# A change to a kernel

A Trainium2 kernel in raw Bass. Each change is traced through the code before it is run; then its result is given, and at the end why.

## The inputs

From the reference program:

~~~python
D_MODEL = 1024
BATCH = 1
SEQ = 512
DEPTH = 1
POOL_WINDOWS = (2, 4, 8, 16)
POOL_GROUPS = len(POOL_WINDOWS)
POOL_GROUP_DIM = D_MODEL // 16
POOL_WIDTH = POOL_GROUPS * POOL_GROUP_DIM
ATTN_PATTERNS = ((128, 1), (512, 4), (2048, 16))
N_ATTN_GROUPS = len(ATTN_PATTERNS)
HEAD_DIM = 64
HEADS_PER_GROUP = 4
N_ATTN_HEADS = N_ATTN_GROUPS * HEADS_PER_GROUP
ATTN_WIDTH = N_ATTN_HEADS * HEAD_DIM
ATTN_OUT_WIDTH = HEADS_PER_GROUP * HEAD_DIM
ROPE_THETA = 10000.0
BLOCK = 128
N_BRANCHES = 2
IN_WIDTH = POOL_WIDTH + 3 * ATTN_WIDTH + N_BRANCHES * D_MODEL
D_FF = ((8 * D_MODEL // 3 + 255) // 256) * 256
N_MOD = 9
EPS = 1e-6
DEPTH_2 = 2
N_MIXERS = 2
N_CONV_LAYERS = (DEPTH_2 + N_MIXERS - 1) // N_MIXERS
N_ATTN_LAYERS = DEPTH_2 // N_MIXERS
CONV_WIDTH = 3
N_HEADS = 16
KV_LATENT = 128
N_IDX_HEADS = 8
IDX_DIM = 64
TOPK_MAX = 256
Q_BLOCK = 128
ATTN_IN_WIDTH = N_HEADS * KV_LATENT + KV_LATENT + N_IDX_HEADS * IDX_DIM + IDX_DIM + N_IDX_HEADS
N_BUCKETS = 32
def setup_inputs(seed=0):
    out = dict(first_inputs(seed))
    for name, value in second_inputs(seed + 1).items():
        if name != "x":
            out[name + "_2"] = value
    return out
def setup_inputs(seed=0):
    import zlib
    import numpy as np
    out = dict(_drawn_inputs(seed))
    spreads = {}
    factors = {'g_norm_ffn1': 4.297,
     'g_norm_mix': 4.205,
     'pool_scale': 2.729,
     'g_norm_ffn2': 4.483,
     'kv_norm_g_2': 8.0,
     'kidx_ln_g_2': 8.0,
     'kidx_ln_b_2': 8.0,
     'router_bg_2': 6.78,
     'router_be_2': 8.0}
    for name, (base, spread) in spreads.items():
        noise = np.random.default_rng([zlib.crc32(name.encode()), seed]).standard_normal(out[name].shape)
        drawn = base * np.exp(spread * noise) if base else spread * noise
        out[name] = __import__('jax').numpy.asarray(drawn.astype(out[name].dtype))
    for name, factor in factors.items():
        out[name] = (out[name] * factor).astype(out[name].dtype)
    return out
~~~

## The kernel

This version passes the check below. Parts that the changes do not touch are left out, as marked.

~~~python
from contextlib import ExitStack
import numpy as np
import concourse.bass as bass
from concourse import mybir
F32 = mybir.dt.float32
I32 = mybir.dt.int32
U32 = mybir.dt.uint32
F32R = mybir.dt.float32r
ALU = mybir.AluOpType
ACT = mybir.ActivationFunctionType
AXX = mybir.AxisListType.X
P = 128
SEQ = 512
D = 1024
# ... lines 15 to 31 left out
HEADS2 = 16
# ... lines 33 to 37 left out
D_EXP = 256
# ... lines 39 to 43 left out
CHUNK = 2048
WBUF = 3
# ... lines 46 to 50 left out
PC = {}
# ... lines 52 to 57 left out
CC = {}
# ... lines 59 to 65 left out
def constants():
# ... lines 67 to 89 left out
    for tile in range(2):
        for half in range(2):
            w = 2 ** (1 + 2 * tile + half)
            at = CC["recip"] + tile * SEQ
            c[64 * half:64 * half + 64, at:at + SEQ] = (np.float32(1) / np.minimum(t + 1, w).astype(np.float32))[None]
# ... lines 95 to 105 left out
        self.eng, self.sem, self.n = eng, sem, 0
# ... lines 107 to 111 left out
def build(nc, A, out):
    with ExitStack() as ctx:
# ... lines 114 to 116 left out
        def sem(name):
            if name not in _sems:
                _sems[name] = ctx.enter_context(nc.semaphore(name))
            return _sems[name]
# ... lines 121 to 147 left out
        with nc.sbuf_tensor("arena", [P, 28544], F32) as arena, nc.sbuf_tensor("ring", [P, RING, CHUNK], F32) as ring:
            pass
        parts = sb("parts", [P, 28544], F32R)
# ... lines 151 to 154 left out
        before = keep[:, CC["before"]:CC["before"] + P]
# ... lines 156 to 159 left out
        def area(at, *shape):
            n = int(np.prod(shape))
            assert at + n <= 28544, (at, shape)
            v = arena[:, at:at + n]
# ... lines 164 to 168 left out
        def rounded(at, a, b):
            assert at + a * b <= 28544
            return parts[:, at:at + a * b].rearrange("p (a b) -> p a b", a=a)
        def col(name, i=0):
            return par[:, PC[name] + i:PC[name] + i + 1]
        spread = nc.dram_tensor("bias_spread", [P, HEADS2, 640], F32, kind="Internal").ap()
        scratch = nc.dram_tensor("bias_rows", [HEADS2, 640], F32, kind="Internal").ap()
        lnrows = nc.dram_tensor("ln_rows", [8, D], F32, kind="Internal").ap()
        xtok = area(0, TT, D)
        G = area(0, FT, SEQ)
        AC = area(11264, 2, 2, 256)
        UP = (rounded(12288, KT, SEQ), rounded(16384, KT, SEQ))
        UP_MIX = (rounded(4096, KT, SEQ), rounded(9728, KT, SEQ))
        WHI = rounded(20480, WBUF, CHUNK)
# ... lines 183 to 185 left out
        WHM = rounded(14432, 3, CHUNK)
        WHG = rounded(20576, 1, CHUNK)
# ... lines 188 to 218 left out
        XTH = rounded(0, TT, D)
        XTL = rounded(8192, TT, D)
        SEL32 = SEL.bitcast(F32)
        FIRST = rounded(4096, TT, PAIRS)
# ... lines 223 to 226 left out
        SWT = [rounded(8704 + SEQ * g if g < 7 else 20992, 1, SEQ)[:, 0] for g in range(8)]
        YSH = (rounded(12288, 8, 512), rounded(0, 8, 512))
        YSL = (rounded(16384, 8, 512), rounded(21504, 8, 512))
        BEFORE = rounded(21504, 1, P)[:, 0]
        ONES = rounded(21632, 1, P)[:, 0]
# ... lines 232 to 234 left out
        HM = area(23040, 2, 2 * WIN)
        LG = area(23296, TT, 72)
        RK = area(23600, 2048)
        EA = rounded(23600 + 1024, TT, 64)
        WH = rounded(25648, 2 * TT, 2)
        WROW = area(25664, 2, 512)
        WSLOT = area(26688, 24)
        REM = area(27392, MAX_ROUNDS * EXPERTS)
        startf = area(27904, EXPERTS)
        STI = arena[:, 27968:27968 + MAX_ROUNDS * EXPERTS].bitcast(I32)
        plan = arena[:, 28480:28485].bitcast(I32)
        Q2 = area(0, HEADS2, SEQ)
        TOE = area(8192, HEADS2, SEQ)
        CKV = area(16384, TT, LATENT)
        CKVT = area(16896, SEQ)
        SM = area(17408, 3, SEQ)
        QI = area(18944, 4, SEQ)
        KI = area(20992, TT, P)
        KIT = area(21504, SEQ)
# ... lines 254 to 261 stand in the diff
        W8 = area(26896, TT, 8)
        DS = area(26928, 512)
        ROW2 = area(27440, D)
        def grouped(tokens, t):
            return tokens[:, t].rearrange("p (k a) -> p k a", k=KT)
        def byrow(t):
            return HT[:, t].rearrange("p (a k) -> p k a", k=KT)
        def query_bank(h):
            return bank[2 + h] if h < 2 else bank[4 + h % 4]
        def probs(u):
            qb, h = u // HEADS2, u % HEADS2
# ... lines 273 to 278 stand in the diff
            return col(("ln1_", "ln2_")[j % 2] + which, 8 * (j // 2) + k)
        def tall(w, c0, n):
            return w[:, c0:c0 + n].rearrange("(k p) n -> p k n", p=P)
        def flat(w, k0, nk, c0, n):
            return w[k0 * P:(k0 + nk) * P, c0:c0 + n].rearrange("(k p) n -> p k n", p=P)
        stream_a, stream_b = [], []
        def ffn_at(i, c):
            return first[f"ffn{i}"] + (2 * c if i else (0 if c == 0 else 5 + 4 * (c - 1)))
        def ada_of(c):
            a = ADA_FIRST + (0 if c == 0 else 3 + 2 * (c - 1))
            return list(range(a, a + (3 if c in (0, 10) else 2)))
        first = {}
        def outs(stream, name, w, kts):
            first[name] = len(stream)
            n = 0
            for half in range(2):
                for k0 in range(0, kts, 4):
                    n += 1
                    nk = min(4, kts - k0)
                    stream.append((flat(w, k0, nk, 512 * half, 512), nk, 512, name + "_used", n))
# ... lines 299 to 330 left out
        outs(stream_a, "mix_out", A["w_out"], KT)
        ffn_stream(1)
        first["conv"] = len(stream_a)
        for j in range(4):
            for which, at in enumerate((1024, 2048, 0)):
                stream_a.append((tall(A["conv_w_in"], at + 256 * j, 256), KT, 256,
# ... lines 337 to 344 left out
        outs(stream_b, "dsa_out", A["attn_w_out"], HEADS2)
# ... lines 346 to 356 left out
        def slot_b(n):
            if n < 3:
                return n
            return 4 - n % 2 if n < first["dsa_out"] else (n - first["dsa_out"]) % RING
# ... lines 361 to 363 left out
        for which in "ab":
            for n, slot in enumerate(slots[which]):
                if which == "a" and n == first["branch"]:
                    held[0], held[1], held[4], held[5] = [("mix_tile", MIX + v) for v in (14, 16, 16, 16)]
                if which == "b" and n == first["dsa_out"]:
# ... lines 369 to 374 left out
        splits, split_at = [], {}
        for name, which, ns in [
# ... lines 377 to 380 left out
                ("mix_out", "a", range(first["mix_out"], first["mix_out"] + 4)),
                ("ffn1", "a", [ffn_at(1, c) + w for c in range(FT // 2) for w in range(2)]),
                ("ffn1_out", "a", range(first["ffn1_out"], first["ffn1_out"] + 12)),
                ("conv", "a", range(first["conv"], first["conv"] + 12)),
                ("conv_out", "a", range(first["conv_out"], first["conv_out"] + 4)),
                ("dsa_q", "b", range(3, 11)),
                ("dsa_out", "b", range(first["dsa_out"], first["dsa_out"] + 8))]:
            split_at[name] = len(splits)
            splits += [(which, n) for n in ns]
        tiles_at, n_ = {}, 0
        for name, m in (("ffn0", KT), ("ffn0_out", 2 * FT), ("mix", KT), ("mix_out", KT), ("ffn1", KT), ("ffn1_out", 2 * FT),
                        ("conv", KT), ("conv_out", KT), ("dsa_q", KT),
                        ("dsa_out", 2 * HEADS2)):
            tiles_at[name] = n_
            n_ += m
        def high(i):
            which, n = splits[i]
            _, nk, cols, _, _ = streams[which][n]
            buf = WHI[:, i % WBUF, 0:nk * cols]
            m, g = i - split_at["mix"], i - split_at["gates"]
            if 0 <= m < 9:
# ... lines 402 to 407 stand in the diff
        def high_free(i):
            g = i - split_at["gates"]
            if 0 <= g < 3:
                return ("mix_tile", MIX) if g else None
            if 0 <= i - split_at["mix"] < 3 or i == split_at["dsa_q"]:
                return None
            if i == split_at["dsa_q"] + 1:
                return ("kv_mm", 2)
            which, n = splits[i - (2 if 0 <= g < 8 or 0 <= i - split_at["dsa_q"] < 8 else WBUF)]
            return streams[which][n][3:]
        def both(i):
            buf, nk, cols = high(i)
            which, n = splits[i]
            low = ring_low[:, slots[which][n], 0:nk * cols]
            return [v.rearrange("p (k n) -> p k n", k=nk) for v in (buf, low)]
        def wview(slot, nk, n):
            return ring[:, slot, 0:nk * n].rearrange("p (k n) -> p k n", k=nk)
        def chunk(which, n):
            _, nk, cols, _, _ = streams[which][n]
            return wview(slots[which][n], nk, cols)
        def landed(eng, which, n, more=0):
            eng.wait_ge(sem(f"w_{slots[which][n]}"), 16 * count[which][n] + more)
        ATT = dict(mm=16, s=16, max=16, e=16, ri=16, p=16, tp=8, pt=8, pv=16, y=8)
        OUTS = ("ffn0_out", "mix_out", "ffn1_out", "conv_out", "dsa_out")
# ... lines 432 to 436 left out
        def _(sp):
            def load(which, n):
                src, nk, cols, _, _ = streams[which][n]
                slot = slots[which][n]
                sp.dma_start(wview(slot, nk, cols), src).then_inc(sem(f"w_{slot}"), 16)
            def matrix(layer, j, e, q, s):
# ... lines 443 to 445 left out
                nk, cols = (KT, D_EXP) if j < 2 else (2, D)
                sp.wait_ge(sem(f"moe{layer}_{('ab', 'ab', 'y')[j]}"), q * 2 + (s - 1))
                rows = one.rearrange("a (p k) n -> p (a k) n", p=P)
                sp.dma_start(wview(slot, nk, cols), rows).then_inc(sem(f"w_m{layer}{slot}"), 16)
# ... lines 450 to 462 left out
            for layer in range(2):
                used = last_use["ab"[layer]]
                for slot in (0, 1, 3, 4, 2, 5):
# ... lines 466 to 469 left out
                    nk, cols = (KT, D_EXP) if j < 2 else (2, D)
                    one = A[w][layer, slot // 3]
                    rows = one.rearrange("(p k) n -> p k n", p=P)
                    sp.dma_start(wview(slot, nk, cols), rows).then_inc(sem(f"w_m{layer}{slot}"), 16)
# ... lines 474 to 502 left out
        def _(pool):
# ... lines 504 to 526 left out
            for name, dst in (("rot", rotm), ("mod4", mod4)):
                pool.dma_start(dst, A["consts"][:, CC[name]:CC[name] + P]).then_inc(mixc, 16)
# ... lines 529 to 561 left out
            for layer in range(2):
# ... lines 563 to 571 left out
                def window(e, s):
                    at = pool.value_load(STI[0:1, bass.ds(e, 1)] if not isinstance(e, int) else STI[0:1, e:e + 1],
                                         min_val=0, max_val=PAIRS)
                    pool.tensor_copy(XW[:, s], XST[:, :, bass.ds(at, WIN)]).then_inc(xw, 1)
# ... lines 576 to 594 left out
                if layer == 0:
# ... lines 596 to 601 left out
                    pool.dma_start(scratch, VB[0:HEADS2]).then_inc(sem("bias_dma"), 16)
# ... lines 603 to 605 left out
                    shifted = bass.AP(spread.tensor, P - 1, [[HEADS2 * 640 - 1, P], [640, HEADS2], [1, SEQ]])
# ... lines 607 to 617 left out
        def _(act):
# ... lines 619 to 622 left out
            def evac(dst, src, s):
                A_(dst, src, ACT.Copy).then_inc(sem(s), 1)
            act.wait_ge(sem("par"), 16)
            A_(csil[:], par[:, PC["c"]:PC["c"] + KT], ACT.Silu).then_inc(sem("csil"), 1)
            act.wait_ge(sem("x_in"), 16)
            for t in range(TT):
                st.did(A_(U[:, 2 * t:2 * t + 2], xtok[:, t].rearrange("p (a b) -> p a b", a=2), ACT.Square,
                          accum_out=small[:, 60 + t:61 + t]))
            for k in range(KT):
                act.wait_ge(sem("x_tp"), k + 1)
                evac(H[:, k], bank[k % 4][:], "x_h")
            def weights_high(i, j=None, more=0):
                which, n = splits[i]
                landed(act, which, n, more)
                if i >= WBUF and high_free(i):
                    s, v = high_free(i)
                    act.wait_ge(sem(s), v if j is None else j)
                buf, nk, cols = high(i)
                A_(buf, ring[:, slots[which][n], 0:nk * cols], ACT.Copy).then_inc(sem("w_high"), 1)
            def tile_high(dst, src):
                A_(dst, src, ACT.Copy).then_inc(sem("t_high"), 1)
# ... lines 644 to 650 stand in the diff
                            act.wait_ge(sem(name + "_used"), q - 1)
                        k0 = 4 * (q % (n // 2))
# ... lines 653 to 659 stand in the diff
                for k in tiles:
                    act.wait_ge(sem("h"), 8 * (i - 1) + k + 1)
                    A_(U[:, k], H[:, k], ACT.Square).then_inc(sem("squares"), 1)
            def norm(i, shift, split=False):
                if i == 0:
                    act.wait_ge(sem("pool_step"), 4)
                    st.wait()
                A_(small[:, 56:57], epsc[:, 0:1], ACT.Sqrt)
                if i:
                    squares(i, range(4, KT))
                    act.wait_ge(sem("sumsq"), i)
                A_(small[:, 48:52], bank[0][:, 0:4] if i else small[:, 60:64], ACT.Sqrt, scale=1.0 / D,
                   bias=epsc[:, 0:1]).then_inc(sem("root"), 1)
                if i == 0:
                    weights_high(0)
                    weights_high(1)
                if i == 1:
                    weights_high(split_at["mix"])
                for k in range(KT):
                    act.wait_ge(sem("normed"), 8 * i + k + 1)
                    if split:
                        A_(UP[0][:, k], U[:, k], ACT.Identity, bias=shift(k)).then_inc(sem("t_high"), 1)
                        continue
                    A_(U[:, k], U[:, k], ACT.Identity, bias=shift(k)).then_inc(sem("u"), 1)
                    if k:
                        act.wait_ge(sem("u"), k)
                        tile_high(UM[0][:, k - 1], U[:, k - 1])
                if i == 1:
                    act.wait_ge(sem("u"), KT)
                    tile_high(UM[0][:, KT - 1], U[:, KT - 1])
            def ffn(i):
                a, silu, base, s0 = sem("ffn_a"), sem("ffn_silu"), FT * i, split_at[f"ffn{i}"]
                def tile(j, r):
                    act.wait_ge(a, j + (base + 1))
                    dst = G[:, j] if isinstance(j, int) else G[:, bass.ds(j, 1)].rearrange("p a s -> p (a s)")
                    A_(dst, bank[2 * (r % 2)][:], ACT.Silu).then_inc(silu, 1)
                weights_high(s0 + 2)
                for j in range(2):
                    tile(j, j)
                weights_high(s0 + 3)
                with act.Fori(0, 3) as it:
                    for r in range(3):
                        more = it * (16 if i else 32)
                        weights_high(s0 + 4 + 2 * r, it * 6 + (base + 2 * r + 2), more)
                        for s in range(2):
                            tile(it * 6 + (2 + 2 * r + s), s)
                        weights_high(s0 + 5 + 2 * r, it * 6 + (base + 2 * r + 4), more)
                weights_high(s0 + 22)
# ... lines 708 to 713 left out
                out_high(f"ffn{i}_out", FT, lambda k: G[:, k], UP, ready, 1 + 2 * i)
# ... lines 715 to 789 left out
            weights_high(split_at["mix"] + 1)
            weights_high(split_at["mix"] + 2)
            for m in range(MIX):
# ... lines 793 to 805 left out
                if m % 2 and 5 <= m < 18:
                    weights_high(split_at["mix"] + (m + 1) // 2)
            weights_high(split_at["gates"] + 1)
# ... lines 809 to 825 left out
            def turned(p):
                act.wait_ge(sem("att_tp"), p + 1)
# ... lines 828 to 834 left out
            for p in range(1, 8):
# ... lines 836 to 839 left out
                if p < 7:
                    weights_high(split_at["gates"] + p + 1)
# ... lines 842 to 845 left out
            out_high("mix_out", KT, lambda k: MG[:, k], UP_MIX, lambda k: None, 2)
            weights_high(split_at["ffn1"])
            weights_high(split_at["ffn1"] + 1)
            norm(2, lambda k: mod[:, 48 + k:49 + k], True)
            ffn(1)
            for i in range(2):
                weights_high(split_at["conv"] + i)
            norm(3, lambda k: epsc[:, 2:3], True)
            weights_high(split_at["conv"] + 2)
# ... lines 855 to 861 left out
            for d in range(KT):
# ... lines 863 to 868 left out
                if d % 2:
                    for i in range(3 if d < 7 else 1):
                        weights_high(split_at["conv"] + 3 * (d // 2 + 1) + i)
            residual(7)
            out_high("conv_out", KT, lambda k: BC[:, k], UP, lambda k: conv_ready(k))
# ... lines 874 to 876 left out
            weights_high(split_at["dsa_q"])
# ... lines 878 to 880 left out
            for k in range(KT):
                tile_high(UQ[0][:, k], U[:, k])
            weights_high(split_at["dsa_q"] + 1)
            act.wait_ge(sem("var"), 1)
            A_(DS[:, 216:224], DS[:, 192:200], ACT.Sqrt).then_inc(sem("sdev"), 1)
            def query(h):
                act.wait_ge(sem("dsa_q"), h + 1)
                A_(Q2[:, h], query_bank(h)[:], ACT.Copy, scale=-LATENT ** -0.5).then_inc(sem("q2"), 1)
# ... lines 889 to 903 left out
            for h in range(2, HEADS2):
                if h % 2 == 0 and h < 14:
                    weights_high(split_at["dsa_q"] + h // 2 + 1)
                query(h)
            units = [(qb, h) for qb in range(TT) for h in range(HEADS2)]
            for i in range(len(units) + 3):
                if i < len(units):
                    n = (units[i][0] + 1) * P
                    act.wait_ge(sem("att_max"), ATT["max"] + i + 1)
                    A_(S2[:, i % 4, 0:n], S2[:, i % 4, 0:n], ACT.Exp, scale=-1.0, bias=DS[:, i:i + 1],
                       accum_out=DS[:, 64 + i:65 + i]).then_inc(sem("att_e"), 1)
                if 0 <= i - 1 < len(units):
                    u = i - 1
                    n = (units[u][0] + 1) * P
                    act.wait_ge(sem("att_ri"), ATT["ri"] + u + 1)
                    A_(S2[:, u % 4, 0:n], S2[:, u % 4, 0:n], ACT.Copy, scale=DS[:, 128 + u:129 + u])\
                        .then_inc(sem("att_p"), 1)
                if i >= 3:
                    u = i - 3
                    n = (units[u][0] + 1) * P
                    if u % 2 == 0:
                        act.wait_ge(sem("att_tp"), ATT["tp"] + u + 1)
                        if u >= 8:
# ... lines 927 to 934 stand in the diff
        @block.vector
        def _(dve):
            st = Steps(dve, sem("dve_step"))
            TSc, STT, TTn = nc.vector.tensor_scalar, nc.vector.scalar_tensor_tensor, nc.vector.tensor_tensor
            def seq(ins):
                st.did(ins)
                st.wait()
            dve.wait_ge(sem("par"), 16)
            dve.wait_ge(sem("csil"), 1)
            def ada(n, a, r, more=0, buf=AC):
                landed(dve, "a", n, more)
                if not isinstance(a, int) or a >= ADA_FIRST:
                    dve.wait_ge(sem("ada_mm"), a - 1)
                elif a >= 4:
                    dve.wait_ge(sem("ada_mm"), a - 3)
                w = chunk("a", n)
                for k in range(KT):
                    acc = buf[:, r % 2, k % 2]
# ... lines 953 to 960 left out
                TTn(buf[:, r % 2, 0], buf[:, r % 2, 0], buf[:, r % 2, 1], ALU.add).then_inc(sem("ada_step"), 1)
            def ada_mod(a, r, at=4):
                dve.wait_ge(sem("ada_mm"), a + 1)
                if isinstance(a, int):
                    dst, b = mod[:, 2 * a:2 * a + 2], par[:, PC["b_ada"] + 2 * a:PC["b_ada"] + 2 * a + 2]
                else:
                    dst, b = mod[:, bass.ds(a * 2, 2)], par[:, bass.ds(a * 2 + PC["b_ada"], 2)]
                TTn(dst, bank[at + r % 2][:, 0:2 * P:P], b, ALU.add).then_inc(sem("ada_mod"), 1)
# ... lines 969 to 972 left out
                           in1=par[:, g:g + 8], op0=ALU.add, op1=ALU.mult))
            def modulated_gates(i):
                a = 24 * i
                st.did(TSc(gates[:, 8 * i:8 * i + 8], mod[:, a + 16:a + 24], (0.5, 1.0, 0.5)[i], None, ALU.mult))
            def weights_low(i, j=None):
                dve.wait_ge(sem("w_high"), (i if j is None else j) + 1)
                n = slots[splits[i][0]][splits[i][1]]
                buf, nk, cols = high(i)
                TTn(ring_low[:, n, 0:nk * cols], ring[:, n, 0:nk * cols], buf.bitcast(F32), ALU.subtract)\
                    .then_inc(sem("w_low"), 1)
            def tile_low(m, pair, at, src):
                dve.wait_ge(sem("t_high"), m + 1)
                TTn(pair[1][:, at], src, pair[0][:, at].bitcast(F32), ALU.subtract).then_inc(sem("t_low"), 1)
            def out_low(name, kts, rhs, pair, first_half, presum=None, idle=None, half_at=None):
                n = 2 * -(-kts // 4)
                m = tiles_at[name]
                for q in range(n):
                    if q == 2 and idle:
# ... lines 991 to 1002 stand in the diff
                        st.did(TTn(U[:, 0], U[:, 0], U[:, 1], ALU.add))
                        st.did(TTn(U[:, 2], U[:, 2], U[:, 3], ALU.add))
                        st.wait()
                        TTn(U[:, 0], U[:, 0], U[:, 2], ALU.add).then_inc(sem("presum"), 1)
            def roots(i):
                dve.wait_ge(sem("root"), i + 1)
                seq(nc.vector.reciprocal(small[:, 52:56], small[:, 48:52]))
                for t in range(TT):
                    TSc(diag[:, t], ident, small[:, 52 + t:53 + t], None, ALU.mult).then_inc(sem("diag"), 1)
            def norm(i, gain, parts_of=None, shift=None):
                if i:
                    roots(i)
                dve.wait_ge(sem("rstd"), i + 1)
                def rest(k):
                    dve.wait_ge(sem("t_high"), tiles_at[parts_of] + k + 1)
                    high_part = UP[0][:, k].bitcast(F32)
                    if shift is None:
                        i = TTn(UP[1][:, k], U[:, k], high_part, ALU.subtract)
                    else:
                        i = STT(out=UP[1][:, k], in0=U[:, k], scalar=shift(k), in1=high_part,
# ... lines 1023 to 1031 left out
            def ffn(i):
                b, g, silu, base, s0 = sem("ffn_b"), sem("ffn_g"), sem("ffn_silu"), FT * i, split_at[f"ffn{i}"]
                def tile(j, r):
                    dve.wait_ge(silu, j + (base + 1))
                    dve.wait_ge(b, j + (base + 1))
                    dst = G[:, j] if isinstance(j, int) else G[:, bass.ds(j, 1)].rearrange("p a s -> p (a s)")
                    TTn(dst, bank[2 * (r % 2) + 1][:], dst, ALU.mult).then_inc(g, 1)
# ... lines 1039 to 1045 left out
                def pair(c, it, s_next):
                    now = None if it is None else it * 6
                    n = 3 if c in (0, 10) else 2
                    for s in range(2):
                        if i == 0:
                            some_ada(c, it, range(1, n) if s else range(1))
                        if s_next[s] is not None:
                            weights_low(s_next[s], None if it is None else it * 6 + s_next[s])
                        j = 2 * c + s
                        tile(j if it is None else it * 6 + j, s)
                pair(0, None, (s0 + 2, s0 + 3))
                with dve.Fori(0, 3) as it:
                    for r in range(3):
                        pair(1 + r, it, (s0 + 4 + 2 * r, s0 + 5 + 2 * r))
                pair(10, None, (s0 + 22, None))
# ... lines 1061 to 1068 left out
                out_low(f"ffn{i}_out", FT, lambda k: G[:, k], UP,
# ... lines 1070 to 1150 left out
            weights_low(0)
            weights_low(1)
# ... lines 1153 to 1156 left out
            weights_low(split_at["mix"])
            for k in range(KT):
# ... lines 1159 to 1162 left out
                tile_low(tiles_at["mix"] + k, UM, k, U[:, k])
            weights_low(split_at["mix"] + 1)
            dve.wait_ge(sem("tables"), 2)
            weights_low(split_at["mix"] + 2)
            for r in range(12):
                if r % 2 == 0:
                    weights_low(split_at["mix"] + (3, 4, 5, 6, 8, 9)[r // 2])
                    if r == 6:
                        weights_low(split_at["mix"] + 7)
                if r % 2 == 0 and r // 2 <= ADA_ALL - ADA_FFN:
                    a = ADA_FFN + r // 2
                    if a < ADA_ALL:
                        ada(ada_mix[a], a, a, buf=AC_MIX)
# ... lines 1176 to 1189 left out
            def masked(p):
                c = p % CLASSES
                dve.wait_ge(sem("att_mm"), 2 * p + 2)
                if p >= 2:
                    dve.wait_ge(sem("att_tp"), p - 1)
# ... lines 1195 to 1215 left out
            def mixed(p):
                hp, c = p // CLASSES, p % CLASSES
                dve.wait_ge(sem("att_pv"), 2 * p + 2)
                nc.vector.tensor_copy(YA[:, hp, c:SEQ:CLASSES], bank[4][:, 0:P]).then_inc(sem("att_y"), 1)
            weights_low(split_at["gates"] + 1)
            for p in range(8):
# ... lines 1222 to 1225 left out
                if 1 <= p < 7:
                    weights_low(split_at["gates"] + p + 1)
            mixed(7)
            dve.wait_ge(sem("att_y"), 8)
# ... lines 1230 to 1238 left out
            out_low("mix_out", KT, lambda k: MG[:, k], UP_MIX, lambda: gated_add("mix_out", 2, 8, 0), 2)
            weights_low(split_at["ffn1"])
            gated_add("mix_out", 2, 8, 1)
            weights_low(split_at["ffn1"] + 1)
            norm(2, lambda k: gains[:, 16 + k:17 + k], "ffn1", lambda k: mod[:, 48 + k:49 + k])
            ffn(1)
            weights_low(split_at["conv"])
            gated_add("ffn1_out", 6, 16, 1)
            weights_low(split_at["conv"] + 1)
            norm(3, lambda k: col("g_final", k), "conv")
            weights_low(split_at["conv"] + 2)
            st.did(nc.vector.memset(CU[:, :, 0:2], 0.0))
            st.wait()
            for d in range(KT):
# ... lines 1253 to 1261 left out
                if d % 2:
                    for i in range(2 if d < 7 else 1):
                        weights_low(split_at["conv"] + 3 * (d // 2 + 1) + i)
                dve.wait_ge(sem("conv_b"), d + 1)
                TTn(BC[:, d], bank[b3 + 2][:], cv, ALU.mult).then_inc(sem("conv_bc"), 1)
                if d % 2 and d < 7:
                    weights_low(split_at["conv"] + 3 * (d // 2 + 1) + 2)
# ... lines 1269 to 1272 left out
            out_low("conv_out", KT, lambda k: BC[:, k], UP, lambda: None)
# ... lines 1274 to 1276 left out
            def moe(l):
# ... lines 1278 to 1285 left out
                el, oh, tie, oh1, oh2, rest8 = [r[:, at:at + 32].rearrange("p (t e) -> p t e", t=TT)
                                                for at in (336, 368, 400, 432, 464, 496)]
                E0, E1, RN, tmp = [r[:, at:at + 256].rearrange("p (t n) -> p t n", t=TT)
                                   for at in (528, 1792, 1280, 1536)]
# ... lines 1290 to 1376 left out
                def collect(e, s):
                    at = dve.value_load(STI[0:1, e:e + 1] if isinstance(e, int) else STI[0:1, bass.ds(e, 1)],
# ... lines 1379 to 1381 left out
                    w = YST[:, :, bass.ds(at, WIN)]
# ... lines 1383 to 1423 left out
            TSc(VB[0:HEADS2, 0:512], bank[6][0:HEADS2, :], -1.0, None, ALU.mult).then_inc(sem("vb"), 1)
            TSc(VB[0:HEADS2, 512:640], bank[7][0:HEADS2, 0:P], -1.0, None, ALU.mult).then_inc(sem("vb"), 1)
            weights_low(split_at["dsa_q"])
# ... lines 1427 to 1467 left out
            for k in range(KT):
                tile_low(tiles_at["dsa_q"] + k, UQ, k, U[:, k])
            weights_low(split_at["dsa_q"] + 1)
# ... lines 1471 to 1486 left out
            for r in range(TOPK // 8):
                if r in (0, 4, 7, 9, 12, 14):
                    weights_low(split_at["dsa_q"] + 2 + (0, 4, 7, 9, 12, 14).index(r))
# ... lines 1490 to 1497 left out
            TSc(CAUSAL[:, 0], causal, -1.0, None, ALU.mult).then_inc(sem("mask"), 1)
            nc.vector.tensor_copy(IDENT[:, 0], ident).then_inc(sem("mask"), 1)
# ... lines 1500 to 1503 left out
            units = [(qb, h) for qb in range(TT) for h in range(HEADS2)]
            dve.wait_ge(sem("bias_dma"), 80)
            for i in range(len(units) + 8):
                if i < len(units):
# ... lines 1508 to 1510 left out
                    dve.wait_ge(sem("att_mm"), ATT["mm"] + i + 1)
                    if i >= 4:
                        dve.wait_ge(sem("att_tp"), ATT["tp"] + i - 3)
                    nc.vector.tensor_tensor_reduce(S, bank[i % 2][:, 0:n], TOE[:, h, SEQ - n:SEQ], 1.0, 3.0e38,
                                                   ALU.add, ALU.min, DS[:, i:i + 1]).then_inc(sem("att_max"), 1)
                if 0 <= i - 1 < len(units):
                    u = i - 1
                    dve.wait_ge(sem("att_e"), ATT["e"] + u + 1)
                    nc.vector.reciprocal(DS[:, 128 + u:129 + u], DS[:, 64 + u:65 + u]).then_inc(sem("att_ri"), 1)
                if i >= 3 and i % 2 == 0 and i - 3 < len(units):
                    u = i - 3
                    n = (units[u][0] + 1) * P
                    dve.wait_ge(sem("att_tp"), ATT["tp"] + u + 1)
                    if u >= 8:
                        dve.wait_ge(sem("att_pv"), ATT["pv"] + u // 4 - 1)
                    nc.vector.tensor_copy(probs(u), bank[3][:, 0:n].rearrange("p (j q) -> p j q", q=P))\
                        .then_inc(sem("turned_odd"), 1)
                for g in given_at(i - 1):
                    qb, h = units[4 * g]
# ... lines 1530 to 1535 stand in the diff
            moe(1)
        @block.tensor
        def _(pe):
            mm, tp = nc.tensor.matmul, nc.tensor.transpose
            pe.wait_ge(sem("pool_step"), 1)
            def ada(a, r, at=4, buf=AC, half=None):
                pe.wait_ge(sem("ada_step"), steps_before(a) + ADA_STEPS)
                if not isinstance(a, int) or a >= 2:
                    pe.wait_ge(sem("ada_mod"), a - 1)
                for j in range(2):
                    x = mm(bank[at + r % 2][:, P * j:P * j + P], buf[:, (r if half is None else half) % 2, 0, P * j:P * j + P],
                           ones[:], start=True, stop=True)
                x.then_inc(sem("ada_mm"), 1)
            def ada_columns(a):
                landed(pe, "a", a)
                if a >= 2:
                    pe.wait_ge(sem("ada_mod"), a - 1)
                w = chunk("a", a)
# ... lines 1554 to 1575 left out
            for a in range(0, ADA_FIRST, 2):
                ada(a, a, half=a // 2)
                ada_columns(a + 1)
                if a == 2:
                    pe.wait_ge(sem("x_in"), 16)
                    pe.wait_ge(sem("keep"), 16)
                    for k in range(KT):
                        if k >= 4:
                            pe.wait_ge(sem("x_h"), k - 3)
                        for t in range(TT):
                            i = tp(bank[k % 4][:, P * t:P * t + P], xtok[:, t, P * k:P * k + P], ident)
                        i.then_inc(sem("x_tp"), 1)
                if a == 4:
                    rstd(0)
                    tp(bank[7][0:64, 0:P], par[:, PC["ln1_g"]:PC["ln1_g"] + 64], ident).then_inc(sem("side_tp"), 1)
            def passes(o, w, cols, x, first_, last_):
                for n, (a, b) in enumerate(((w[0], x[0]), (w[0], x[1]), (w[1], x[0]))):
                    i = mm(o, a[:, cols[0], cols[1]], b,
                           start=first_ and n == 0, stop=last_ and n == 2)
                return i
            def ffn(i):
                a, b, g, base, s0 = sem("ffn_a"), sem("ffn_b"), sem("ffn_g"), FT * i, split_at[f"ffn{i}"]
                def pair(c, r, it):
                    for s in range(2):
# ... lines 1600 to 1603 left out
                        if it is None and r == s == 0:
                            for k in range(KT):
                                pe.wait_ge(sem("t_low"), tiles_at[f"ffn{i}"] + k + 1)
                                for which, sm in enumerate((a, b)):
                                    x = passes(bank[which][:], both(s0 + which), (k, slice(0, P)),
                                               (UP[0][:, k], UP[1][:, k]), k == 0, k == KT - 1)
                                    if k == KT - 1:
                                        x.then_inc(sm, 1)
                        for which, sm in enumerate((a, b)) if it is not None or r + s else ():
# ... lines 1613 to 1615 left out
                            for k in range(KT):
                                x = passes(bank[2 * s + which][:], w, (k, slice(P * s, P * s + P)),
                                           (UP[0][:, k], UP[1][:, k]), k == 0, k == KT - 1)
# ... lines 1619 to 1622 left out
                pair(0, 0, None)
                with pe.Fori(0, 3) as it:
                    for r in range(3):
                        pair(it * 3 + (1 + r), 1 + r, it)
                pair(10, 10, None)
# ... lines 1628 to 1630 left out
                outproj(f"ffn{i}_out", FT, UP, 1 + 2 * i)
            def outproj(name, kts, x, norm_no=None):
                i, t = split_at[name], tiles_at[name]
                n = -(-kts // 4)
                def product(half, c, k, d):
                    q = half * n + c
                    at = 4 * (q % 2) + k - 4 * c
                    return passes(bank[4 * half + d][:], both(i + q), (k - 4 * c, slice(P * d, P * d + P)),
                                  (x[0][:, at], x[1][:, at]), k == 0, k == kts - 1)
# ... lines 1640 to 1645 left out
                                pe.wait_ge(sem("t_low"), t + k + (half * kts if kts > KT else 0) + 1)
                                for d in range(4):
                                    last = product(half, c, k, d)
                            last.then_inc(sem(name + "_used"), 1)
                            continue
                        if norm_no is not None:
                            sums(norm_no, 0, True, "presum", 1 + OUTS.index(name))
                        pe.wait_ge(sem("t_low"), t + kts + (kts if kts > KT else 0))
                        for d in range(4):
                            for k in tiles:
                                last = product(half, c, k, d)
                            if d < 3:
                                last.then_inc(sem("out_bank"), 1)
                            else:
                                last.then_inc(sem(name + "_used"), 1)
                            if d == 2 and norm_no is not None:
                                sums(norm_no, 4, False, "squares", 8 * norm_no - 3)
            def token_output(name, kts, x, turn, logits):
# ... lines 1664 to 1670 stand in the diff
                                  start=(k == m == 0), stop=(k == kts - 1 and m == 2))
                    return last
                def ready(half, c):
                    pe.wait_ge(sem("w_low"), i + half * n + c + 1)
                    pe.wait_ge(sem("t_low"), tl + 4 * c + 4 + (kts if half and kts > KT else 0))
                for half, c in [(0, c) for c in range(n)] + [(1, c) for c in range(n - 2)]:
                    ready(half, c)
                    for k in range(4 * c, 4 * c + 4):
                        for t in range(TT):
                            last = product(half, c, k, t)
                    last.then_inc(sem(name + "_used"), 1)
                for t in range(TT):
                    for c in (n - 2, n - 1):
                        if t == 0:
                            ready(1, c)
                        for k in range(4 * c, 4 * c + 4):
                            last = product(1, c, k, t)
                        if t == TT - 1:
# ... lines 1689 to 1698 left out
            def turn_tokens(j, t):
# ... lines 1700 to 1703 left out
                for h in range(2):
                    for k in range(4):
                        x = tp(turned_banks(j, t)[h][:, P * k:P * k + P], HT[:, t, P * (4 * h + k):P * (4 * h + k) + P], ident)
# ... lines 1707 to 1734 left out
            for m in range(4, MIX):
                pe.wait_ge(sem("mix_evac"), m - 3)
                if m < 18:
                    c, j = (m - 4) // 2, m % 2
                    pe.wait_ge(sem("w_low"), split_at["mix"] + c + 1)
                    for k in range(KT):
                        if m == 4:
                            pe.wait_ge(sem("t_low"), tiles_at["mix"] + k + 1)
                        x = passes(bank[m % 4][:], both(split_at["mix"] + c), (k, slice(P * j, P * j + P)),
                                   (UM[0][:, k], UM[1][:, k]), k == 0, k == KT - 1)
                else:
# ... lines 1746 to 1748 left out
                    for k in range(KT):
                        w = [v[:, at:at + 2, 256 * k:256 * k + 256] for v, at in ((WHM, 1), (ring_low, lo))]
# ... lines 1751 to 1762 left out
            def scores(p):
                hp, c = p // CLASSES, p % CLASSES
                pe.wait_ge(sem("att_s"), 2 * p)
                for g in range(3):
                    for s in range(2):
                        R = slice(64 * s, 64 * s + 64)
                        keys = K[R, hp, :] if g == 0 else K[R, 2 * g + hp, c:SEQ:CLASSES]
                        dst = bank[2 * s][:] if g == 0 else bank[2 * s + 1][:, P * (g - 1):P * g]
                        x = mm(dst, Q[R, 2 * g + hp, c:SEQ:CLASSES], keys, start=True, stop=True)
# ... lines 1772 to 1781 left out
            def turned(p):
                pe.wait_ge(sem("att_p"), 2 * p + 2)
                pe.wait_ge(sem("att_y"), p)
                for s in range(2):
                    for j in range(6):
                        dst = bank[4 + s][:, P * j:P * j + P] if j < 4 else bank[6][:, P * (2 * s + j - 4):P * (2 * s + j - 3)]
                        x = tp(dst, S1[:, 2 * (p % 2) + s, P * j:P * j + P], ident)
                x.then_inc(sem("att_tp"), 1)
# ... lines 1790 to 1817 left out
            pe.wait_ge(sem("att_y"), 8)
# ... lines 1819 to 1827 left out
            outproj("mix_out", KT, UP_MIX, 2)
# ... lines 1829 to 1831 left out
            def residual(g):
# ... lines 1833 to 1835 left out
                for k in range(4):
                    x = tp(bank[6 + g % 2][:, P * k:P * k + P], U[:, 4 * (g % 2) + k, P * (g // 2):P * (g // 2) + P], ident)
                x.then_inc(sem("side_tp"), 1)
            for j in range(4):
                for s in range(2):
# ... lines 1841 to 1844 left out
                    if d == 0:
                        pe.wait_ge(sem("w_low"), split_at["conv"] + 2)
                        for k in range(KT):
                            pe.wait_ge(sem("t_low"), tiles_at["conv"] + k + 1)
                            for which in range(2):
                                x = passes(bank[which][:], both(split_at["conv"] + which), (k, slice(0, P)),
                                           (UP[0][:, k], UP[1][:, k]), k == 0, k == KT - 1)
                                if k == KT - 1:
                                    x.then_inc(sem(names[which]), 1)
                    for which in range(3) if d else (2,):
# ... lines 1855 to 1857 left out
                        for k in range(KT):
                            x = passes(bank[3 * s + which][:], w, (k, slice(P * s, P * s + P)),
                                       (UP[0][:, k], UP[1][:, k]), k == 0, k == KT - 1)
# ... lines 1861 to 1865 left out
            token_output("conv_out", KT, UP, lambda t: turn_tokens(0, t), lambda t: logits_of(0, t))
            def moe(l):
# ... lines 1868 to 1914 left out
                def turn(e, s):
                    pe.wait_ge(sem(f"moe{l}_h"), e + 1)
                    tp(bank[2 + s][:, 0:P], HB[:, s], ident).then_inc(sem(f"moe{l}_tp"), 1)
# ... lines 1918 to 1936 left out
                for s in range(8):
                    x = tp(bank[6][:, 2 * s:2 * s + 2], WROW[0:2, s // 4, P * (s % 4):P * (s % 4) + P], ident[0:2, 0:2])
                x.then_inc(sem("moe_wcol"), 1)
                for g in range(8):
                    if g >= 3:
                        pe.wait_ge(sem("moe_swt"), 8 * l + g - 2)
                    for t in range(TT):
                        x = tp(bank[(1, 3, 7)[g % 3]][:, P * t:P * t + P], SEL32[:, t, P * g:P * g + P], ident)
# ... lines 1945 to 1960 left out
                def slots_up(g):
# ... lines 1962 to 1964 left out
                    for k in range(4):
                        x = tp(bank[g % 4][:, P * k:P * k + P], YST[:, 4 * half + k, P * s:P * s + P], ident)
# ... lines 1967 to 1994 left out
            mm(bank[6][0:HEADS2, :], RB[0:BUCKETS], BKT[0:BUCKETS, 0:512], start=True, stop=True)
            mm(bank[7][0:HEADS2, 0:P], RB[0:BUCKETS], BKT[0:BUCKETS, 512:640], start=True, stop=True)\
# ... lines 1997 to 2024 left out
            for j in range(2):
                for k in range(KT):
                    pe.wait_ge(sem("t_high"), tiles_at["dsa_q"] + k + 1)
                    for n in range(2):
                        mm(query_bank(j)[:], w[n][:, k, P * j:P * j + P], UQ[0][:, k], start=(k == n == 0), stop=False)
            for j in range(2):
                for k in range(KT):
                    pe.wait_ge(sem("t_low"), tiles_at["dsa_q"] + k + 1)
                    x = mm(query_bank(j)[:], w[0][:, k, P * j:P * j + P], UQ[1][:, k], start=False, stop=(k == KT - 1))
                x.then_inc(sem("dsa_q"), 1)
            pe.wait_ge(sem("ckv"), 4)
            pe.wait_ge(sem("vb"), 2)
            for t in range(TT):
                x = tp(bank[6][:, P * t:P * t + P], CKV[:, t], ident)
            x.then_inc(sem("kv_tp"), 1)
            pe.wait_ge(sem("ki"), 4)
            for t in range(TT):
                x = tp(bank[7][:, P * t:P * t + P], KI[:, t], ident)
# ... lines 2043 to 2057 left out
            for h in range(2, HEADS2):
# ... lines 2059 to 2065 left out
                x.then_inc(sem("dsa_q"), 1)
            units = [(qb, h) for qb in range(TT) for h in range(HEADS2)]
            def logits(u):
                qb, h = units[u]
                n = (qb + 1) * P
                if u >= 2:
                    pe.wait_ge(sem("att_max"), ATT["max"] + u - 1)
                mm(bank[u % 2][:, 0:n], Q2[:, h, qb * P:qb * P + P], CKVT[:, 0:n], start=True, stop=False)
                mm(bank[u % 2][:, 0:n], IDENT[:, 0], MASK[:, qb - 1, 0:n] if qb else CAUSAL[:, 0], start=False, stop=True)\
# ... lines 2075 to 2078 left out
            def turned(u):
                if u % 2:
                    pe.wait_ge(sem("turned_odd"), u // 2 + 1)
                else:
                    pe.wait_ge(sem("att_pt"), ATT["pt"] + u // 2 + 1)
            for i in range(len(units) + 7):
                if i < len(units):
                    logits(i)
                if 0 <= i - 3 < len(units):
                    u = i - 3
                    pe.wait_ge(sem("att_p"), ATT["p"] + u + 1)
                    if u >= 2:
                        turned(u - 2)
                    for j in range(units[u][0] + 1):
                        x = tp(bank[2 + u % 2][:, P * j:P * j + P], S2[:, u % 4, P * j:P * j + P], ident)
                    x.then_inc(sem("att_tp"), 1)
                g, j = (i - 7) // 4, (i - 7) % 4
                if i >= 7 and g < 16 and j <= units[4 * g][0]:
                    qb = units[4 * g][0]
                    if j == 0:
                        turned(4 * g + 2)
                        turned(4 * g + 3)
                        if g >= 2:
                            pe.wait_ge(sem("att_y"), ATT["y"] + g - 1)
# ... lines 2103 to 2105 left out
            pe.wait_ge(sem("att_y"), ATT["y"] + 16)
            token_output("dsa_out", HEADS2, UP, lambda t: turn_tokens(2, t), lambda t: logits_of(1, t))
# ... lines 2108 to 2128 left out
    parts = []
# ... lines 2130 to 2138 left out
~~~

## The check

Each version is built for the chip and then run in the instruction-level simulator with its race detector on. The run must end, and the outputs must be finite and agree with the reference within bounds. A version can fail by a data race, a semaphore race, a deadlock, NaN or inf, wrong values, a read of memory that it has not written, or a refusal by the build. The simulator fills memory that was never written with NaN and refuses most reads of bytes that still belong to an earlier tile.

## Change 1, to the kernel above

~~~diff
--- before.py
+++ after.py
@@ -254,8 +254,8 @@
         IR = area(22016, 2, SEQ)
         S2 = area(23040, 4, SEQ)
         MASK = rounded(18944, 3, SEQ)
-        CAUSAL = rounded(20480, 1, P)
-        IDENT = rounded(20608, 1, P)
+        CAUSAL = rounded(25088, 1, P)
+        IDENT = rounded(25216, 1, P)
         VB = area(25600, 640)
         BKT = area(26240, 640)
         RB = area(26880, 16)
@@ -273,6 +273,8 @@
             return PT4[:, u // 4 % 2, 0:qb + 1, P * (h % 4):P * (h % 4) + P]
         def given_at(i):
             return [g for g in range(16) if 4 * g + 7 + g // 4 == i]
+        def out_slot(name, q):
+            return 4 * ((q + (name == "dsa_out")) % 2)
         def turned_banks(j, t):
             return (bank[2 * t % 4], bank[2 * t % 4 + 1]) if j == 1 else (bank[t], bank[4 + t])
         def ln_col(j, which, k):
@@ -402,6 +404,8 @@
                 buf = WHM[:, m % 3]
             if 0 <= g < 8:
                 buf = ring_low[:, g % 2] if g else WHG[:, 0]
+            if i >= split_at["dsa_out"]:
+                buf = WHI[:, (i - split_at["dsa_out"]) % WBUF, 0:nk * cols]
             if 0 <= i - split_at["dsa_q"] < 8:
                 buf = ring_low[:, 2 if (i - split_at["dsa_q"]) % 2 else 5]
             return buf, nk, cols
@@ -644,7 +648,7 @@
             def out_high(name, kts, rhs, dst, ready, norm_no=None):
                 n = 2 * -(-kts // 4)
                 for q in range(n):
-                    if q or name == "dsa_out" or name == "mix_out":
+                    if q or name == "mix_out":
                         weights_high(split_at[name] + q)
                     if kts > KT or q < n // 2:
                         if kts > KT and q >= 2:
@@ -653,7 +657,7 @@
                         for k in range(k0, min(k0 + 4, kts)):
                             if q < n // 2:
                                 ready(k)
-                            tile_high(dst[0][:, 4 * (q % 2) + k - k0], rhs(k))
+                            tile_high(dst[0][:, out_slot(name, q) + k - k0], rhs(k))
                     if q == n // 2 + 1 and norm_no is not None:
                         squares(norm_no, range(4))
             def squares(i, tiles):
@@ -927,8 +931,10 @@
                             act.wait_ge(sem("att_pv"), ATT["pv"] + u // 4 - 1)
                         A_(probs(u), bank[2][:, 0:n].rearrange("p (j q) -> p j q", q=P), ACT.Copy)\
                             .then_inc(sem("att_pt"), 1)
-            act.wait_ge(sem("att_y"), ATT["y"] + 16)
-            out_high("dsa_out", HEADS2, lambda k: Q2[:, k], UP, lambda k: None)
+                if i == 3 * HEADS2:
+                    weights_high(split_at["dsa_out"])
+            out_high("dsa_out", HEADS2, lambda k: Q2[:, k], UP,
+                     lambda k: act.wait_ge(sem("att_y"), ATT["y"] + 13 + k // 4))
             layer_norm(2)
             moe(1)
             layer_norm(3)
@@ -991,12 +997,13 @@
                         idle()
                     if q == (half_at or n // 2 + 1):
                         first_half()
-                    if q or name == "dsa_out" or name == "mix_out":
+                    if q or name == "mix_out":
                         weights_low(split_at[name] + q)
                     if kts > KT or q < n // 2:
                         k0 = 4 * (q % (n // 2))
                         for k in range(k0, min(k0 + 4, kts)):
-                            tile_low(m, pair, 4 * (q % 2) + k - k0, rhs(k))
+                            if q or name != "dsa_out":
+                                tile_low(m, pair, out_slot(name, q) + k - k0, rhs(k))
                             m += 1
                     if presum is not None and q == min(n // 2 + 2, n - 1):
                         dve.wait_ge(sem("squares"), 8 * presum - 4)
@@ -1530,6 +1537,11 @@
                     dve.wait_ge(sem("att_pv"), ATT["pv"] + g + 1)
                     nc.vector.tensor_copy(Q2[:, h:h + 4, qb * P:qb * P + P],
                                           bank[4 + g % 2][:].rearrange("p (h q) -> p h q", h=4)).then_inc(sem("att_y"), 1)
+                    if g == 14:
+                        for k in range(4):
+                            tile_low(tiles_at["dsa_out"] + k, UP, out_slot("dsa_out", 0) + k, Q2[:, k])
+                if i == 3 * HEADS2 + 2:
+                    weights_low(split_at["dsa_out"])
             dve.wait_ge(sem("resid"), 8)
             out_low("dsa_out", HEADS2, lambda k: Q2[:, k], UP, lambda: deep_out("dsa_out", 4, 2, 0), half_at=6)
             layer_norm(2, lambda t: deep_out("dsa_out", 4, 2, 1, (t,)))
@@ -1664,7 +1676,7 @@
                 i, tl, n = split_at[name], tiles_at[name], kts // 4
                 def product(half, c, k, t):
                     q = half * n + c
-                    at = 4 * (q % 2) + k - 4 * c
+                    at = out_slot(name, q) + k - 4 * c
                     w = both(i + q)
                     for m, (a, b) in enumerate(((x[0], w[0]), (x[0], w[1]), (x[1], w[0]))):
                         last = mm(bank[4 * half + t][:], a[:, at, P * t:P * t + P], b[:, k - 4 * c, :],
~~~

### Trace

1. Hunks in order.
 - CAUSAL and IDENT move from arena words 20480 and 20608 to 25088 and 25216 (128 words each).
 - `out_slot` gives `dsa_out` tile slots 4, 0, 4, 0… and leaves every other name at 0, 4, 0, 4….
 - `high(i)`: the `dsa_out` splits use `WHI[:, (i - first) % WBUF]`, so split 0 goes to WHI slot 0.
 - `out_high` and `out_low` skip the q=0 weight split for `dsa_out`. ACT now runs it at loop trip i=48 and DVE at i=50.
 - The ACT wait `att_y` +16 is replaced by +13+k//4 per tile.
 - DVE runs the four q=0 `tile_low` calls after copy g=14 inside its unit loop.
 - PE `product` indexes UP with `out_slot`.

2. Map in arena words:
 - Q2 is 0–8192 and TOE 8192–16384.
 - CKV is 16384–16896, CKVT to 17408, SM to 18944, MASK 18944–20480.
 - KI is 20992–21504, KIT to 22016, IR to 23040.
 - S2 is 23040–25088: slot 0 at 23040, 1 at 23552, 2 at 24064, 3 at 24576.
 - VB is at 25600.
 - UP[0] is 12288–16384 and UP[1] 16384–20480.
 - WHI slot 0 is 20480–22528, slot 1 is 22528–24576, slot 2 is 24576–26624.

3. Does the new CAUSAL/IDENT place clash? The range 25088–25344 sits between the end of S2 (25088) and VB (25600), so no attention operand named in the printed map lies there. Readers use the same names, and DVE writes them under those names (`TSc(CAUSAL[:, 0], …)`, `tensor_copy(IDENT[:, 0], …)`). Both are F32R views, as before. The move clears WHI slot 0.

4. ACT at i=48: `weights_high(split_at["dsa_out"])` writes 20480–22528, over QI[:, 3], KI, KIT and the first half of IR. At that trip ACT has passed `att_max` +49. DVE issued that reduce after its whole top-k section, and PE issued logits 48 after its indexer matmuls. DVE's wait on `att_mm` carries the PE order into the DVE increment. Those readers on PE and DVE are therefore behind.
 `high_free` for this split gives `splits[i-3]`, which is dsa_q split 5. That was consumed before the queries finished, so there is no cycle. The load is gated by `held` lines that are left out. Nothing printed makes it depend on the end of attention.

5. DVE at i=50 waits for `w_high` of that split. ACT reaches it after trip 48, which needs `att_max` +49, `att_ri` +48 and `att_tp` +45 (u=44, the last even u at or below 45). DVE has issued 51 reduces and 50 reciprocals by then, so no deadlock. The order of `w_high` increments is kept, because no other split comes between.

6. Tile q=0. `out_slot("dsa_out", 0)` is 4, so ACT writes UP[0][4..7] = 14336–16384, which is TOE heads 12–15. ACT's last exp waits `att_max` +64, so all TOE reads are done.
 Heads 0–3 need copies g=0, 4, 8, 12, and 13+0 covers g=12. For k=4–7 the wait is 14 (g=13), for 8–11 it is 15, for 12–15 it is 16. The Q2 reads are covered.

7. DVE `tile_low` after g=14: `given_at(66)` contains 14 (56+7+3), so this is trip 67. It writes UP[1][4..7] = 18432–20480, which is the last 512 words of SM and all of MASK. MASK's last reader is logits 63, and DVE waited `att_mm` +64 at trip 63. CKV, still needed by the product of g=15, is at 16384–16896 and untouched. This explains the swapped slots.
 `tile_low` waits for `t_high` from ACT, which needs only `att_y` +13 (g=12 was copied at trip 62) and the end of the ACT loop. That loop needs `att_ri` +64 (DVE trip 64) and `att_tp` +63. No cycle. `out_low` skips the four calls but still advances m, so the later counts hold.

8. The removed wait `att_y` +16 also ordered ACT behind the last reads of S2. Which waits still cover the WHI writes that follow?
 ACT's loop runs i=0 to 66. The transpose wait sits under `if u % 2 == 0`, so the last one is u=62 at i=65: `att_tp` +63. At i=66, u=63 is odd and ACT waits for nothing. The transpose of u=63 is awaited only by DVE, at trip 66.

9. q=1: `weights_high` writes WHI slot 1 = 22528–24576, over S2 slots 0, 1 and 2. Their last readers are the transposes of u=60, 61 and 62. `att_tp` +63 covers them, since the skill's TensorE page gives matmuls (a transpose is one) program-order completion. This one closes.

10. q=2: `weights_high(split_at[name] + 2)` writes WHI slot 2 = 24576–26624, all 2048 words (nk=4, cols=512). Its first 512 words, 24576–25088, are exactly S2 slot 3, which holds u=63 (63 % 4 = 3). PE reads it at PE trip 66: `tp(bank[2 + u % 2]…, S2[:, u % 4, …], ident)`, four 128-column blocks.
 Is that read ordered before the ACT write? ACT's waits in between:
 - `att_y` +13 for k=0–3 and +14 for k=4–7.
 - `high_free` of q=1 and q=2, which are dsa_q splits 6 and 7.
 - The landing of chunks 1 and 2.
 The `dsa_out_used` wait for q=2 stands in the tile part, after `weights_high`, so it does not help. The `att_y` +15 wait for k=8 also comes after it.

11. Does `att_y` +14 imply transpose 63? Copy g=13 runs at DVE trip 63, as `given_at(62)` holds 13 (52+7+3). By then DVE's transpose waits reach `att_tp` +60 at most (`i - 3` at trip 63), with odd u=59 waited at trip 62. PE issues the product of g=13 at trips 59 to 62, before transpose 63 at trip 66. So +14 says nothing about transpose 63.
 The landing semaphore could help only if the SP load of slot 2 waited on late attention. Those lines are left out, and the printed dsa_q use of that slot ends before attention. CAUSAL and IDENT in the same WHI slot are safe, since logits 63 is covered by `att_max` +64.

12. Could timing save it? ACT runs about four tiles, one 2048-word copy and four more tiles first, so the transpose would usually have finished. The values would then be right. The Trainium skill's overview calls the engines independent, synchronising only through semaphores, so elapsed time is no order, and the race detector is on.

13. Other places. PE `product` reads the slots that `out_slot` writes, and slot reuse from q=2 waits `_used` q-1. UP[1][0..3] over CKV is written only after the DVE loop, which waited `att_pv` for g=15. Those hold.

14. Forecast: the printed waits leave ACT's write of WHI slot 2 unordered with PE's transpose of unit 63 out of S2 slot 3. It is a write after read that only the removed full `att_y` wait had covered. No deadlock or wrong index was found ahead of it. A reported data race is expected; the one reservation is the unseen gating of the slot 2 load.

Verdict before the run: it fails with a data race (chance of passing: 13 in 100).

### Result

The version failed with a data race.

~~~text
RaceCondition: Single-core race (core 0)
WRITE(parts) without proper synchronization with prior op READ(arena) which is PE instruction #9987, but this WRITE is only synchronized with PE instructions through #9985.
Prior Instruction I-13660 :  PE Matmult wait:S[turned_odd]>=31 out=[dt.float32@bank3_set:[[512, 128], [1, 128]]] in=[dt.float32@keep_set:[[1538, 128], [1, 128]], dt.float32@arena_set+24576:[[28544, 128], [1, 128]]] start_tensor_calc=True stop_tensor_calc=True is_transpose=True tile_size=(128, 128) tile_position=(0, 0) 
Current Instruction I-2779 : ACT Activation wait:S[dsa_q]>=16 out=[dt.float32r@parts_set+24576:[[28544, 128], [1, 2048]]] in=[dt.float32@ring_set+4096:[[12288, 128], [1, 2048]], 0, 1, 0] func=ActivationFunctionType.Copy  update:S[w_high]++1
~~~

## Trying a fix

Step 10 found it: the ACT write at parts+24576 from ring+4096 is split q=2 into WHI slot 2. PE #9987 is the unit-63 transpose of S2 slot 3, and ACT is ordered only through #9985. Waiting for `att_tp` +64 before `out_high` supplies the edge.

~~~diff
--- before.py
+++ after.py
@@ -934,4 +934,5 @@
                 if i == 3 * HEADS2:
                     weights_high(split_at["dsa_out"])
+            act.wait_ge(sem("att_tp"), ATT["tp"] + len(units))
             out_high("dsa_out", HEADS2, lambda k: Q2[:, k], UP,
                      lambda k: act.wait_ge(sem("att_y"), ATT["y"] + 13 + k // 4))
~~~

The last `att_tp` increment sits on the final block of transpose 63, so count 8 + 64 covers all its reads of S2 slot 3. That transpose needs `att_p` +64, given at ACT trip 64, and `turned_odd` 31, given at DVE trip 64; neither needs the output tiles, so no cycle arises. The early weight split and the staged `att_y` waits stay. A race hidden behind this one, in left-out lines or later splits, is the remaining risk. Chance of passing: 88 in 100.

The patched version passed the check.

The run confirms that the added wait orders ACT behind transpose 63 and that no second fault shows; the patched version was not run on a chip. It cures the fault and keeps every part of the change. It orders slightly more than needed: tiles q=0, copy q=1 and tiles q=1 now also wait, giving up their possible overlap with transpose 63. The narrower place is directly before `weights_high` of q=2.

## Why change 1 failed

The deciding rule is that a write needs a semaphore path from the last reader of the bytes on another engine. It comes from the code's own waits, with the Trainium skill's overview stating that engines synchronise only through semaphores. Before the change, `act.wait_ge(sem("att_y"), ATT["y"] + 16)` stood ahead of every `dsa_out` weight copy.

A chip is exposed too: an early copy would corrupt the last unit's probabilities (inferred, not run).

The trace in hindsight. The forecast was right, and steps 8, 10 and 11 decided it.

Step 7 is false in "g=12 was copied at trip 62": `given_at` gives 48+7+3 = 58, so the copy is at DVE trip 59. Its no-cycle finding survives.

The failing run settles the reservation in steps 11 and 14: the unseen gating of the slot 2 load does not order the write behind the transpose. Step 4's load gating rested on left-out lines. The trace named no second fault, and the patched version showed none.

To carry over. When one full wait before a block of buffer writes is replaced by finer waits on the data it reads, list for each overwritten range its last reader on another engine and find the wait that still covers it, above all where a loop waits only on even units.
